# A change to a kernel

A Trainium2 kernel in raw Bass. Each change is traced through the code before it is run; then its result is given, and at the end why.

## The inputs

From the reference program:

~~~python
D_MODEL = 1024
BATCH = 1
SEQ = 128
DEPTH = 1
DEC_BATCH = 1
DEC_SEQ = 1024
PAST_LEN = 128
GRID_W = 64
D_MIX = D_MODEL
D_HY = D_MIX // 2
D_ML = D_MIX - D_HY
ML_HEADS = 4
ML_HD = D_ML // ML_HEADS
CHUNK = 128
HY_BANDS = 16
HY_EMB = 2 * HY_BANDS + 1
HY_FFN = 64
HY_DECAY_TARGET = 1e-2
HY_FAST_DECAY_PCT = 0.3
HY_SLOW_DECAY_PCT = 1.5
HY_MIN_DECAY = math.log(HY_DECAY_TARGET) / HY_SLOW_DECAY_PCT
HY_MAX_DECAY = math.log(HY_DECAY_TARGET) / HY_FAST_DECAY_PCT
D_FF = 2816
N_GATES = 4 * ML_HEADS
N_IN = 3 * D_HY + 4 * D_ML + N_GATES
N_MOD = 6 * D_MODEL
EPS = 1e-6
F32 = jnp.float32
kernel_name = 'hyena_mlstm_prefix_diffusion_step'
~~~

The reference program's inputs, by name, type and shape:

~~~text
x_prompt: float32 [1, 128, 1024]
x_sample: float32 [1, 1024, 1024]
state_mlstm_C: float32 [1, 1, 2, 4, 128, 128]
state_mlstm_n: float32 [1, 1, 2, 4, 128]
state_mlstm_m: float32 [1, 1, 2, 4]
c: float32 [1, 1024]
c_ctx: float32 [1024]
ada_w: float32 [1, 1024, 6144]
ada_b: float32 [1, 6144]
norm_mix_w: float32 [1, 1024]
w_in: float32 [1, 1024, 3600]
b_gate: float32 [1, 16]
hy_conv_w: float32 [1, 3, 1536]
hy_conv_b: float32 [1, 1536]
hy_filt_w1: float32 [1, 33, 64]
hy_filt_b1: float32 [1, 64]
hy_filt_w2: float32 [1, 64, 64]
hy_filt_b2: float32 [1, 64]
hy_filt_w3: float32 [1, 64, 64]
hy_filt_b3: float32 [1, 64]
hy_filt_w4: float32 [1, 64, 1024]
hy_freq: float32 [1, 64]
hy_bias: float32 [1, 512]
ml_conv_w: float32 [1, 3, 1024]
ml_conv_b: float32 [1, 1024]
ml_norm_w: float32 [1, 512]
w_out: float32 [1, 1024, 1024]
norm_ffn_w: float32 [1, 1024]
ffn_w_up: float32 [1, 1024, 5632]
ffn_conv_w: float32 [1, 3, 3, 5632]
ffn_conv_b: float32 [1, 5632]
ffn_w_down: float32 [1, 2816, 1024]
final_norm_w: float32 [1024]
~~~

## The kernel

This version passes the check below. Parts that the changes do not touch are left out, as marked.

~~~python
import math
from contextlib import ExitStack
import numpy as np
import concourse.bass as bass
from concourse import mybir
F32 = mybir.dt.float32
F32R = mybir.dt.float32r
ALU = mybir.AluOpType
ACT = mybir.ActivationFunctionType
P = 128
D = 1024
KD = D // P
# ... lines 13 to 55 left out
def constants():
# ... lines 57 to 92 left out
    return {n: np.ascontiguousarray(a, dtype=np.float32) for n, a in dict(
        k_z=zT, k_decay=decay, k_fwd=fwd_units, k_inv=inv_units, k_prompt=prompt,
        k_ident=ident, k_mask=mask, k_sel=sel, k_reset=reset).items()}
# ... lines 96 to 237 left out
def project_and_hyena(nc, io, mem, dram, x, h_hi, h_lo, stage, first_memory):
# ... lines 239 to 261 left out
    with Phase(nc, "proj") as ph:
# ... lines 263 to 268 left out
        zeros_set = ph.sem("zeros_set")
# ... lines 270 to 277 left out
        evac = ph.sem("product_copied")
# ... lines 279 to 306 left out
        finished = ph.sem("block_finished")
        y_out = ph.sem("y_out")
        step_sem = ph.sem("dve_step")
        w_out_in = ph.sem("w_out_in")
        w_out_hi = ph.sem("w_out_hi")
        G = io["w_in"][0, :, GOFF:GOFF + 16].rearrange("(k p) c -> p k c", p=P)
        gate_at = ((0, 0), (8, 32), (4, 64), (12, 96))
        NQ = QOFF // P
        units = W_IN_UNITS
        items = []
        for u, c0 in enumerate(units):
            if VOFF <= c0 < GOFF:
                items += [("tokens", g, u) for g in range(3)]
            else:
                items += [("block", c0 // P + b, u) for b in range(2)]
            if u == 0:
                items.append(("gates", 0, 0))
        def kind(n):
            what, b, u = items[n]
            if what != "block":
                return what
            return "x0" if b < CH else "x1" if b < 2 * CH else "hv" if b < NQ else "q" if b < NQ + 4 else "k"
        def count(n, *kinds):
            return sum(kind(i) in kinds for i in range(n + 1))
        CONV = ("x1", "hv", "x0", "q", "k")
        STORED = ("hv", "x0", "q", "k", "tokens")
        def first_item(u):
            return min(n for n, item in enumerate(items) if item[2] == u)
        def last_item(u):
            return max(n for n, item in enumerate(items) if item[2] == u and item[0] != "gates")
        def stage_of(n):
            return stage[:, (count(n, *STORED) - 1) % ST, :]
        def wait_stage_free(eng, n):
            s = count(n, *STORED) - 1
            if s >= ST:
                eng.wait_ge(stored[s % ST], 32 * (s // ST))
        def target(n):
            return x1[:, items[n][1] - CH, :] if kind(n) == "x1" else stage_of(n)
        def product_at(n):
            a = 3 * 512 * (n % 2) + P
            return flat[:, a:a + WT]
        def around(n):
            a = 3 * 512 * (n % 2) + P
            return flat[:, a - 1:a + WT + 1]
        def wait_slot(pe, n):
            if n >= 2:
                if kind(n - 2) in CONV:
                    pe.wait_ge(conved, count(n - 2, *CONV))
                else:
                    pe.wait_ge(evac, count(n - 2, "tokens", "gates"))
        def raw(u):
            return mem["w_raw"][:, 0, :]
        def split_at(u):
            return (u + 1) % 2
        def weights_ready(eng, u):
            if u:
                eng.wait_ge(w_lo_done, u)
        def lo_splitter(n):
            return "dve" if n % 3 == 2 else "pool"
        def wait_lo(eng, n):
            eng.wait_ge(lo_by[lo_splitter(n)], sum(lo_splitter(i) == lo_splitter(n) for i in range(n + 1)))
        def columns(a, g):
            return gathered(a) if g == 2 else a[:, PIECES[g][0]:PIECES[g][1]]
        def chunk(n):
            g = n // KD
            a = full[:, n % FULL, 0:P * len(GROUPS[g])]
            return a.rearrange("p (t c) -> p t c", c=P) if g == 2 else a
        def split_chunk_lo(eng, n):
            g, k = n // KD, n % KD
            eng.wait_ge(hi_done, n + 1)
            eng.tensor_tensor(columns(h_lo[:, k, :], g), chunk(n), columns(h_hi[:, k, :], g).bitcast(F32), ALU.subtract)\
               .then_inc(lo_by[lo_splitter(n)], 1)
        parts = {(10, 2): ("prompt", 0)}
        for c in range(CH):
            parts[6 + c, 2] = ("turn", c)
            parts[7 + c, 0] = ("turn_prompt", c)
        for r in range(8):
            parts[11 + r, 2] = ("sums", r)
        for g, place in enumerate(((21, 2), (22, 2), (23, 1), (24, 0), (24, 2), (25, 2), (26, 2), (27, 2), (28, 2))):
            parts[place] = ("back", g)
# ... lines 387 to 392 stand in the diff
            return stage_of(hv_items[c])
        def constant_raw(h):
            if h == 0:
                return mem["w_raw"][:, 1, 0:4 * P]
            return mem["w_raw"][:, 1, UNIT // 2 * ((h - 1) % 2):UNIT // 2 * ((h - 1) % 2) + UNIT // 2]
        def constant_width(h):
            return 4 * P if h == 0 else UNIT // 2
        def constant_loads(h):
            return 1 if h == 0 else 2 + (h - 1) // 4
        INVERSE = ((1, 2 * P), (0, UNIT), (1, UNIT))
        def by_two(a):
            return a[:].rearrange("p a c -> p (a c)").rearrange("p (t c) -> p t c", c=DH)
        blk = ph.block()
        @blk.sync
        def _(sp):
            sp.wait_ge(gw_zero, 2)
            for c, p in gate_at:
                with nc.allow_non_contiguous_dma(reason="16 gate columns"):
                    sp.dma_start(gw[:, :, p:p + 4], G[:, :, c:c + 4]).then_inc(gw_in, 16)
                    sp.dma_start(gb[p:p + 4, :], io["b_gate"][0, c:c + 4].rearrange("(c o) -> c o", o=1)).then_inc(gw_in, 16)
            def store(n):
                what, b, u = items[n]
                k, src = kind(n), stage_of(n)
                sem = stored[(count(n, *STORED) - 1) % ST]
                if k == "tokens":
                    sp.wait_ge(evac, count(n, "tokens", "gates"))
                    c0 = units[u]
                    name, off = ("v", c0 - VOFF) if c0 < OOFF else ("o", c0 - OOFF)
                    sp.dma_start(dram[name][3 * b:3 * b + 3, :, off:off + 256].rearrange("t p c -> p t c"),
                                 src[:, 0:768].rearrange("p (t c) -> p t c", c=256)).then_inc(sem, 32)
                    return
                if k == "hv":
                    sp.wait_ge(gated, count(n, "hv"))
                elif k == "x0":
                    sp.wait_ge(conved, count(n, *CONV))
                elif k == "q":
                    sp.wait_ge(silued, count(n, "q", "k"))
                else:
                    sp.wait_ge(scaled, count(n, "k"))
                dst = dram[k][b % CH]
                sp.dma_start(dst[:, 0:LS], src[:, 0:LS]).then_inc(sem, 16)
                sp.dma_start(dst[:, LS:T], src[:, PROMPT]).then_inc(sem, 16)
            def load_spectrum(kt):
                if kt < 0:
                    sp.wait_ge(gated, CH)
                    sp.dma_start(by_two(ks)[:, 0:2], dram["kt_prompt"]).then_inc(k_in, 16)
                else:
                    sp.wait_ge(folded, kt + 1)
                    sp.dma_start(ks[:], dram["kt"][kt]).then_inc(k_in, 16)
            def store_spectrum(kt):
                sp.wait_ge(folded, kt + 2)
                if kt < 0:
                    sp.dma_start(dram["yp"], by_two(vs)[:, 0:2]).then_inc(spectrum_out, 16)
                else:
                    sp.dma_start(dram["ys"][kt], cross[:]).then_inc(spectrum_out, 16)
            def load_inverse(e):
                if e:
                    sp.wait_ge(i_lo_done, e)
                else:
                    sp.wait_ge(c_lo_done, 9)
                if e == 0:
                    sp.dma_start(mem["w_raw"][:, 1, 0:2 * P], io["k_prompt"][:, 2 * P:4 * P]).then_inc(i_in, 16)
                else:
                    sp.dma_start(mem["w_raw"][:, 1, :], io["k_inv"][e - 1]).then_inc(i_in, 16)
            def load_y(g):
                if g == 0:
                    sp.wait_ge(sums_done, 9)
                    sp.wait_ge(spectrum_out, 16)
                    sp.dma_start(y_raw[:].rearrange("p (t c) -> p t c", c=DH), dram["yp"]).then_inc(y_in, 16)
                    return
                sp.wait_ge(spectrum_out, 16 * 5)
                sp.wait_ge(y_lo_done, g)
                p, c = (g - 1) // CH, (g - 1) % CH
                dst = y_raw[:].rearrange("p (k a c) -> p k a c", k=2, a=4)
                for kt in range(2):
                    src = dram["ys"][2 * kt + c // 2]
                    sp.dma_start(dst[:, kt], src[:, 4 * p:4 * p + 4, (c % 2) * P:(c % 2 + 1) * P]).then_inc(y_in, 16)
            def load_block(c):
                if c:
                    sp.wait_ge(finished, c)
                if c >= 2:
                    sp.wait_ge(y_out, 16 * (c - 1))
                for n in (hv_items[c], x0_items[c]):
                    s = count(n, *STORED) - 1
# ... lines 477 to 482 left out
            for n in range(len(items)):
                u = items[n][2]
# ... lines 485 to 532 left out
                if kind(n) in STORED:
# ... lines 534 to 536 left out
            total = count(len(items) - 1, *STORED)
# ... lines 538 to 540 left out
        def _(pool):
# ... lines 542 to 559 left out
            for n in range(len(items)):
                u = items[n][2]
                if n == 10:
                    split_constants_lo(0)
                if kind(n) == "k":
                    pool.wait_ge(silued, count(n, "q", "k"))
# ... lines 566 to 576 left out
        def _(pe):
# ... lines 578 to 589 left out
            def weights(n):
                u, c = items[n][2], P * (items[n][1] % 2)
# ... lines 592 to 595 left out
            pe.wait_ge(zeros_set, 4)
# ... lines 597 to 599 left out
                    for k in range(KD):
                        if n == 0:
                            wait_lo(pe, KD * i + k)
                        last = block_pieces(n, *weights(n), PIECES[i:i + 1], [k])
                        if i == 0:
                            norm_chunk(KD + KD * n + k)
                    if i == 2:
                        last.then_inc(product_done, 1)
            def turn(c):
                pe.wait_ge(gated, c + 1)
                if c:
                    pe.wait_ge(v_lo_done, 2 * c)
                for j in range(8):
                    s0 = j // 2 + 512 * (j % 2)
                    last = nc.tensor.transpose(ps[:, 6 + j // 4, (j % 4) * P:(j % 4 + 1) * P], hv_stage(c)[:, s0:s0 + 509:4],
                                               mem["ident"][:])
                last.then_inc(v_turned, 1)
            def turn_prompt(c):
                pe.wait_ge(v_lo_done, 2 * c + 1)
                nc.tensor.transpose(ps[:, 6, 0:P], hv_stage(c)[:, PROMPT], mem["ident"][:]).then_inc(v_turned, 1)
            def sums(h):
                pe.wait_ge(c_lo_done, h + 1)
                if h == 0:
                    pe.wait_ge(v_lo_done, 2 * CH)
                else:
                    pe.wait_ge(read, h)
                ch, cl = c_hi[:].rearrange("p (b k) -> p b k", k=P), c_lo[:].rearrange("p (b k) -> p b k", k=P)
                if h == 0:
                    for i in range(2):
                        last = product(nc, [ps[:, 6 + i, :]], lambda a: ch[:, i, :], lambda a: cl[:, i, :],
                                       lambda a, _: v_hi[:, NT - 1, :], lambda a, _: v_lo[:, NT - 1, :], range(1))
                    last.then_inc(sums_done, 1)
                    return
                sine, half = (h - 1) % 2, (h - 1) // 2 % 2
                on = slice(half * (DH // 2), (half + 1) * (DH // 2))
                for i in range(2):
                    for q in range(2):
                        r = residue(sine, i, q)
                        last = product(nc, [ps[:, 6 + i, q * (DH // 2):(q + 1) * (DH // 2)]], lambda t: ch[:, 2 * r + t, :],
                                       lambda t: cl[:, 2 * r + t, :], lambda t, _: v_hi[:, 2 * r + t, on],
                                       lambda t, _: v_lo[:, 2 * r + t, on], range(2))
                last.then_inc(sums_done, 1)
            def transform_back(g):
                pe.wait_ge(y_lo_done, g + 1)
                pe.wait_ge(i_lo_done, 1 if g == 0 else 2 if g <= CH else 3)
                if g == 0:
                    pe.wait_ge(read, 9)
                elif g >= 2:
                    if g - 2 <= CH:
                        pe.wait_ge(kept, g - 1)
                    else:
                        pe.wait_ge(finished, g - 2 - CH)
                if g == 0:
                    yh, yl = (a[:].rearrange("p (t c) -> p t c", c=DH) for a in (y_hi, y_lo))
                    for c in range(CH):
                        last = product(nc, [ps[:, 6, c * P:(c + 1) * P]], lambda t: yh[:, t, c * P:(c + 1) * P],
                                       lambda t: yl[:, t, c * P:(c + 1) * P], lambda t, _: i_hi[:, 1, t * P:(t + 1) * P],
                                       lambda t, _: i_lo[:, 1, t * P:(t + 1) * P], range(2))
                else:
                    yh, yl = (a[:].rearrange("p (k a c) -> p k a c", k=2, a=4) for a in (y_hi, y_lo))
                    slot = (g - 1) // CH
                    ch, cl = (a[:, slot, :].rearrange("p (r t c) -> p r t c", r=2, t=4) for a in (i_hi, i_lo))
                    pairs = [(a, kt) for a in range(2) for kt in range(2)]
                    for q in range(2):
                        last = product(nc, [ps[:, 6 + g % 2, 256 * q:256 * q + 256]], lambda t: yh[:, t[1], 2 * t[0] + q, :],
                                       lambda t: yl[:, t[1], 2 * t[0] + q, :], lambda t, _: ch[:, q, 2 * t[0] + t[1], :],
                                       lambda t, _: cl[:, q, 2 * t[0] + t[1], :], pairs)
                last.then_inc(back, 1)
            def convolution(n, i):
                what, j = part_at(n, i)
                if what == "turn":
                    turn(j)
                elif what == "turn_prompt":
                    turn_prompt(j)
                elif what == "prompt":
                    sums(0)
                elif what == "sums":
                    sums(j + 1)
                elif what == "back":
                    transform_back(j)
# ... lines 680 to 685 stand in the diff
                    continue
                weights_ready(pe, u)
                if what == "block":
                    block_pieces(n, *weights(n), PIECES, range(0, KD // 2))
                    convolution(n, 0)
                    block_pieces(n, *weights(n), PIECES, range(KD // 2, KD)).then_inc(product_done, 1)
                    convolution(n, 2)
                    continue
                wh, wl = cols(mem["w_hi"][:, split_at(u), :], 256), cols(mem["w_lo"][:, split_at(u), :], 256)
                for i in range(3):
                    a = P * (3 * b + i) + (GAP if 3 * b + i == NT - 1 else 0)
                    last = product(nc, [ps[:, 3 * (n % 2) + i, 0:256]], lambda k: h_hi[:, k, a:a + P], lambda k: h_lo[:, k, a:a + P],
                                   lambda k, _: wh[:, k, :], lambda k, _: wl[:, k, :], range(KD))
                    if i < 2:
                        convolution(n, i)
                last.then_inc(product_done, 1)
                convolution(n, 2)
        def taps_of(n):
            b = items[n][1]
            w, bias, width, j = ("hy_conv_w", "hy_conv_b", 12, b) if b < NQ else ("ml_conv_w", "ml_conv_b", 8, b - NQ)
            return [par[:, PA[w] + width * t + j:PA[w] + width * t + j + 1] for t in range(3)], par[:, PA[bias] + j:PA[bias] + j + 1]
        @blk.scalar
        def _(act):
            def split_unit_hi(u):
                if u >= 2:
                    act.wait_ge(loaded, 16 * (u - 1))
                nc.scalar.activation(mem["w_hi"][:, split_at(u), :], raw(u), ACT.Copy).then_inc(w_hi_done, 1)
            for n in range(CHUNKS):
                g, k = n // KD, n % KD
                act.wait_ge(full_done, n + 1)
                nc.scalar.activation(columns(h_hi[:, k, :], g), chunk(n), ACT.Copy).then_inc(hi_done, 1)
                if n == 13:
                    split_unit_hi(1)
            act.wait_ge(gw_in, 16 * 8)
            nc.scalar.activation(gh[:], gw[:], ACT.Copy).then_inc(gw_hi, 1)
            act.wait_ge(turned, CHUNKS)
            def split_constants_hi(h):
                act.wait_ge(c_in, 16 * constant_loads(h))
                if h:
                    act.wait_ge(sums_done, h)
                n = constant_width(h)
                nc.scalar.activation(c_hi[:, 0:n], constant_raw(h), ACT.Copy).then_inc(c_hi_done, 1)
            def split_inverse_hi(e):
                act.wait_ge(i_in, 16 * (e + 1))
                if e == 0:
                    act.wait_ge(sums_done, 9)
                    act.wait_ge(spectrum_out, 16 * 5)
                elif e >= 2:
                    act.wait_ge(back, 1 if e == 2 else 1 + CH)
                slot, n = INVERSE[e]
                nc.scalar.activation(i_hi[:, slot, 0:n], mem["w_raw"][:, 1, 0:n], ACT.Copy).then_inc(i_hi_done, 1)
            def split_y_hi(g):
                act.wait_ge(y_in, 16 if g == 0 else 16 + 32 * g)
                if g:
                    act.wait_ge(back, g)
                nc.scalar.activation(y_hi[:], y_raw[:], ACT.Copy).then_inc(y_hi_done, 1)
            def convolution(n, i):
                what, j = part_at(n, i)
                if what in ("turn", "turn_prompt"):
                    step = 2 * j + (what == "turn_prompt")
                    act.wait_ge(v_turned, step + 1)
                    cut = slice(j * P, (j + 1) * P)
                    if what == "turn":
                        src = ps[:, 6:8, :].rearrange("p b (t c) -> p (b t) c", c=P)
                        nc.scalar.activation(v_hi[:, 0:8, cut], src, ACT.Copy).then_inc(v_hi_done, 1)
                    else:
                        nc.scalar.activation(v_hi[:, 8, cut], ps[:, 6, 0:P], ACT.Copy).then_inc(v_hi_done, 1)
                        if j == CH - 1:
                            split_constants_hi(0)
                elif what == "prompt":
                    split_constants_hi(1)
                elif what == "sums":
                    act.wait_ge(sums_done, j + 2)
                    if j < 7:
                        split_constants_hi(j + 2)
                    if j % 2 == 0:
                        act.wait_ge(spectrum_out, 16 * (j // 2 + 1))
                    nc.scalar.activation(by_two(cross)[:, 2 * (j % 2) + 1, :], ps[:, 7, :], ACT.Copy).then_inc(odd, 1)
                elif what == "back":
                    act.wait_ge(back, j + 1)
                    if j == 0:
                        nc.scalar.activation(conv_p[:], ps[:, 6, :], ACT.Copy).then_inc(kept, 1)
                    elif j <= CH:
                        nc.scalar.activation(even[:, j - 1, :], ps[:, 6 + j % 2, :], ACT.Copy).then_inc(kept, 1)
                    if 1 <= j < 2 * CH:
                        split_y_hi(j + 1)
                if (n, i) == (20, 2):
                    split_inverse_hi(0)
                    split_y_hi(0)
                if (n, i) == (21, 2):
                    split_inverse_hi(1)
                    split_y_hi(1)
                if (n, i) == (23, 0):
                    split_inverse_hi(2)
            for n in range(len(items)):
                u = items[n][2]
                if items[n][0] == "block":
                    convolution(n, 0)
                elif items[n][0] == "tokens":
                    convolution(n, 0)
                    convolution(n, 1)
                act.wait_ge(product_done, n + 1)
                if n == last_item(u) and u + 2 < len(units):
                    next_unit = u + 2
                else:
                    next_unit = None
                k = kind(n)
                if k == "gates":
                    out = product_at(n)
                    nc.scalar.activation(mem["gates"][:, 0:LS], out[:, 0:LS], ACT.Identity, bias=gb[:, 0:1])
                    nc.scalar.activation(mem["gates"][:, LS:T], out[:, PROMPT], ACT.Identity, bias=gb[:, 0:1]).then_inc(evac, 1)
                elif k == "tokens":
                    wait_stage_free(act, n)
                    slot = ps[:, 3 * (n % 2):3 * (n % 2) + 3, 0:256]
                    nc.scalar.activation(stage_of(n)[:, 0:768].rearrange("p (t c) -> p t c", c=256), slot,
                                         ACT.Copy if units[u] < OOFF else ACT.Sigmoid).then_inc(evac, 1)
                else:
                    w, bias = taps_of(n)
                    if k != "x1":
                        wait_stage_free(act, n)
                    nc.scalar.activation(target(n), product_at(n), ACT.Identity, scale=w[1], bias=bias).then_inc(center_done, 1)
                    if k in ("q", "k"):
                        act.wait_ge(conved, count(n, *CONV))
                        nc.scalar.activation(stage_of(n), stage_of(n), ACT.Silu).then_inc(silued, 1)
                if next_unit is not None:
                    split_unit_hi(next_unit)
                convolution(n, 2)
                if n == len(items) - 2:
                    act.wait_ge(w_out_in, 32)
                    nc.scalar.activation(mem["w_hi"][:, 1, :], mem["w_raw"][:, 1, :], ACT.Copy).then_inc(w_out_hi, 1)
# ... lines 816 to 825 stand in the diff
                g, k = n // KD, n % KD
                dve.wait_ge(turned, n + 1)
                if n >= FULL:
                    wait_lo(dve, n - FULL)
                w = P * len(GROUPS[g])
                parts = ((0, w, 0),) if g < 2 else ((0, P, 0), (P, 2 * P, 1))
                for a, z, j in parts:
                    ins = nc.vector.tensor_scalar(full[:, n % FULL, a:z], ps[:, 6 + n % 2, a:z], mem["gain_mix"][:, k, j:j + 1],
                                                  mem["mod"][:, k, j:j + 1], ALU.mult, ALU.add)
                ins.then_inc(full_done, 1)
                if n >= 2 and lo_splitter(n - 2) == "dve":
                    split_chunk_lo(nc.vector, n - 2)
            split_chunk_lo(nc.vector, CHUNKS - 1)
            step = Chain(dve, step_sem)
            def prompt_products():
                dve.wait_ge(sums_done, 1)
                dve.wait_ge(k_in, 16)
                (ka, kb), t, v = (by_two(ks)[:, i, :] for i in range(2)), by_two(cross), by_two(vs)
                step.do(tt(t[:, 0], ps[:, 6, :], ka, ALU.mult))
                step.do(tt(t[:, 1], ps[:, 7, :], kb, ALU.mult))
                step.do(tt(t[:, 2], ps[:, 6, :], kb, ALU.mult))
                step.do(tt(t[:, 3], ps[:, 7, :], ka, ALU.mult))
                dve.sem_inc(read, 1)
                step.do(tt(v[:, 0], t[:, 0], t[:, 1], ALU.subtract))
                step.do(tt(v[:, 1], t[:, 2], t[:, 3], ALU.add))
                dve.sem_inc(folded, 1)
            def combine_sums(r):
                top, low = by_two(cross)[:, 2 * (r % 2), :], by_two(cross)[:, 2 * (r % 2) + 1, :]
                dve.wait_ge(odd, r + 1)
                step.do(tt(top, ps[:, 6, :], low, ALU.add))
                tt(low, ps[:, 6, :], low, ALU.subtract).then_inc(read, 1)
            def fold(r):
                at_ = r // 2
                dve.wait_ge(read, r + 2)
                if at_ == 0:
                    dve.wait_ge(spectrum_out, 16)
                butterflies(step, tt, vs[:], cross[:])
                dve.wait_ge(k_in, 16 * (at_ + 2))
                ka, kb, va, vb = ks[:, 0:4], ks[:, 4:8], vs[:, 0:4], vs[:, 4:8]
                t = cross
                step.do(tt(t[:, 0:4], vb, kb, ALU.mult))
                step.do(tt(t[:, 4:8], va, kb, ALU.mult))
                step.do(tt(va, va, ka, ALU.mult))
                step.do(tt(vb, vb, ka, ALU.mult))
                step.do(tt(t[:, 0:4], va, t[:, 0:4], ALU.subtract))
                step.do(tt(t[:, 4:8], vb, t[:, 4:8], ALU.add))
                first, second = t[:, 0:8:2], t[:, 1:8:2]
                step.do(tt(vs[:, 0:4], first, second, ALU.add))
                step.do(tt(vs[:, 4:8], first, second, ALU.subtract))
                a, b = vs[:, 0:3:2], vs[:, 1:8:6]
                step.do(tt(t[:, 0:3:2], a, b, ALU.add))
                step.do(tt(t[:, 1:4:2], a, b, ALU.subtract))
                a, b = vs[:, 4:7:2], vs[:, 3:6:2]
                step.do(tt(t[:, 4:8:3], a, b, ALU.add))
                step.do(tt(t[:, 5:7], a, b, ALU.subtract))
                dve.sem_inc(folded, 1)
            def split_inverse_lo(e):
                dve.wait_ge(i_hi_done, e + 1)
                slot, n = INVERSE[e]
                tt(i_lo[:, slot, 0:n], mem["w_raw"][:, 1, 0:n], i_hi[:, slot, 0:n].bitcast(F32), ALU.subtract).then_inc(i_lo_done, 1)
            def split_y_lo(g):
                dve.wait_ge(y_hi_done, g + 1)
                tt(y_lo[:], y_raw[:], y_hi[:].bitcast(F32), ALU.subtract).then_inc(y_lo_done, 1)
            def finish(c):
                gain, gain_p = mem["filter_gain"][:, c:c + 1], mem["filter_gain"][:, CH + c:CH + c + 1]
                dve.wait_ge(v_in, 32 * (c + 1))
                step.do(nc.vector.tensor_scalar_mul(value[:], value[:], par[:, PA["hy_bias"] + c:PA["hy_bias"] + c + 1]))
                dve.wait_ge(kept, 1 + CH)
                pairs = value[:, 0:LS].rearrange("p (v r) -> p r v", r=4)
                first, second = pairs[:, 0:3:2, :], pairs[:, 1:4:2, :]
                step.do(stt(out=first, in0=even[:, c, :].rearrange("p (r v) -> p r v", r=2), scalar=gain, in1=first,
                            op0=ALU.mult, op1=ALU.add))
                step.do(stt(out=value[:, LS:T], in0=conv_p[:, c * P:(c + 1) * P], scalar=gain_p, in1=value[:, LS:T],
                            op0=ALU.mult, op1=ALU.add))
                dve.wait_ge(back, 2 + CH + c)
                step.do(stt(out=second, in0=ps[:, 6 + (1 + CH + c) % 2, :].rearrange("p (r v) -> p r v", r=2), scalar=gain,
                            in1=second, op0=ALU.mult, op1=ALU.add))
                tt(x0[:, c % 2, :], value[:], x0[:, c % 2, :], ALU.mult).then_inc(finished, 1)
            def convolution(n, i):
                what, j = part_at(n, i)
                if what in ("turn", "turn_prompt"):
                    dve.wait_ge(v_hi_done, 2 * j + 1 + (what == "turn_prompt"))
                    cut = slice(j * P, (j + 1) * P)
                    if what == "turn":
                        src = ps[:, 6:8, :].rearrange("p b (t c) -> p (b t) c", c=P)
                        tt(v_lo[:, 0:8, cut], src, v_hi[:, 0:8, cut].bitcast(F32), ALU.subtract).then_inc(v_lo_done, 1)
                    else:
                        tt(v_lo[:, 8, cut], ps[:, 6, 0:P], v_hi[:, 8, cut].bitcast(F32), ALU.subtract).then_inc(v_lo_done, 1)
                elif what == "prompt":
                    prompt_products()
                elif what == "sums":
                    combine_sums(j)
                    if j % 2:
                        fold(j)
                elif what == "back":
                    if 1 <= j < 2 * CH:
                        split_y_lo(j + 1)
                    if j > CH:
                        finish(j - 1 - CH)
                if (n, i) == (20, 2):
                    split_inverse_lo(0)
                    split_y_lo(0)
                if (n, i) == (21, 2):
                    split_inverse_lo(1)
                    split_y_lo(1)
                if (n, i) == (23, 0):
# ... lines 932 to 937 stand in the diff
                if k == "tokens":
                    convolution(n, 1)
                    convolution(n, 2)
                    continue
                w, _ = taps_of(n)
                c = count(n, *CONV)
                dve.wait_ge(center_done, c)
                out, src = target(n), around(n)
                stt(out=out, in0=src[:, 0:WT], scalar=w[0], in1=out, op0=ALU.mult, op1=ALU.add).then_inc(tap_done, 1)
                dve.wait_ge(tap_done, c)
                stt(out=out, in0=src[:, 2:WT + 2], scalar=w[2], in1=out, op0=ALU.mult, op1=ALU.add).then_inc(conved, 1)
                if k == "hv":
                    dve.wait_ge(conved, c)
                    tt(out, out, x1[:, items[n][1] - 2 * CH, :], ALU.mult).then_inc(gated, 1)
                convolution(n, 2)
TWO_PI_PARTS = (6.28125, 0.0019350051879882812, 3.019916050561733e-07)
ROUND = 12582912.0
FW = DH + LP
def modulation_and_taps(nc, io, mem, k_hi, k_lo):
    PARTS, AW, RING = 24, 512, 4
    SIDES, TURN_AT = 4, (2, 7)
    BLOCKS = 6 * KD
    PIECE = FW // 2
    with Phase(nc, "filt") as ph:
        rows = ph.sb("rows", [P, 6, P])
        cond = ph.sb("cond", [P, KD, 2])
        ada = ph.sb("ada", [P, RING, UNIT])
        part_rows = ph.sb("part_rows", [P, 2, AW])
        wide = ph.sb("layer_w", [P, 3, P])
        w4 = ph.sb("w4", [P, 2 * DH])
        w4_pm = ph.sb("w4_pm", [P, 2, DH])
        vec = mem["par"][:, PA["filter_vec"]:PA["filter_vec"] + 4]
        h = ph.sb("h", [P, FW])
        h_hi = ph.sb("h_hi", [P, FW], F32R)
        h_lo = ph.sb("h_lo", [P, FW], F32R)
        w4_hi, w4_lo = k_hi[:, :, NT - 1, :], k_lo[:, :, NT - 1, :]
        summed = ph.sb("summed", [P, 2, 2, DH])
        largest = ph.sb("largest", [P, DH])
        decay = ph.sb("decay", [P, 2, DH])
        size = ph.sb("size", [P, 2, 2, DH])
        arg, turns = (size[:].rearrange("p a b c -> p (a b c)")[:, i * FW:(i + 1) * FW] for i in range(2))
        absum = ph.sb("absum", [P, 2, DH])
        norm = ph.sb("norm", [P, 2 * CH])
        zeroed = ph.sem("zeroed")
        wide_zero = ph.sem("layer_w_zeroed")
        ident_in = ph.sem("ident_in")
        rows_in = ph.sem("rows_in")
        rows1_in = ph.sem("rows1_in")
        mlp_in = ph.sem("mlp_inputs_in")
        w4_in = ph.sem("w4_in")
        decay_in = [ph.sem(f"decay_in{i}") for i in range(2)]
        ada_in = [ph.sem(f"ada_in{i}") for i in range(RING)]
        forward_in = [ph.sem(f"forward_in{i}") for i in range(2)]
        forward_hi = ph.sem("forward_hi")
        forward_lo = ph.sem("forward_lo")
        par_t = ph.sem("params_transposed")
        par_c = ph.sem("params_copied")
        cond_ready = ph.sem("conditions_ready")
        part_done = ph.sem("part_done")
        group_copied = ph.sem("group_copied")
        mod_turned = ph.sem("mod_transposed")
        mod_done = ph.sem("mod_done")
        rows_clear = ph.sem("part_rows_clear")
        mm = ph.sem("mlp_product")
        arg_done = ph.sem("arg_done")
        sin_done = ph.sem("sin_done")
        w4_done = ph.sem("w4_sums_done")
        w4_split = ph.sem("w4_split")
        h_split = ph.sem("h_split")
        product_done = ph.sem("w4_product")
        tapped = ph.sem("taps_done")
        edge = ph.sem("edge_done")
        k_hi_done = ph.sem("k_hi_done")
        k_lo_done = ph.sem("k_lo_done")
        sized = ph.sem("sizes_done")
        accumulated = ph.sem("sizes_accumulated")
        norm_mm = ph.sem("norm_product")
        step_sem = ph.sem("dve_step")
        ps, par = mem["psum"], mem["par"]
        ADA_BANK = 6
# ... lines 1018 to 1414 left out
def gate_rows(nc, io, mem, dram, col, wcb, mrow, q, k, kn, v, work, C):
    ps = mem["psum"]
    gates = mem["gates"]
    with Phase(nc, "rows") as ph:
# ... lines 1419 to 1483 left out
        def _(act):
            step = Chain(act, act_step)
            step.do(nc.scalar.activation(f, gates[ROWS:P, :], ACT.Copy))
            step.do(nc.scalar.activation(e, gates[ROWS:P, :], ACT.Abs))
# ... lines 1488 to 1511 left out
        def _(dve):
# ... lines 1513 to 1527 left out
            step.do(tt(g, gates[0:ROWS, :], b[:], ALU.subtract))
# ... lines 1529 to 1596 left out
        mem.update(mask=outer.sb("mask", [P, 2, P]))
# ... lines 1598 to 2076 left out
def feed_forward(nc, io, mem, x, h_hi, h_lo):
# ... lines 2078 to 2085 left out
    with Phase(nc, "mlp") as ph:
# ... lines 2087 to 2116 left out
        def unit(kind, i, half=0):
            return units.index((kind, i, half))
        def release(u):
            kind, i, half = units[u]
            if kind == "a":
                return up_done, 4 * i + 2
            if kind == "v":
                return up_done, 4 * i + 4
            return down_done, THIRDS * i + THIRDS // 2 * (half + 1)
        def load(sp, u):
            kind, i, half = units[u]
            if kind == "d":
                src = down[512 * i:512 * i + 512, 512 * half:512 * half + 512].rearrange("(j p) c -> p j c", p=P)
                dst = cols(w_raw, 512)
            elif kind == "e":
                src = down[256 * LAST:DFF, :].rearrange("(j p) c -> p j c", p=P)
                dst = cols(w_raw, D)
            else:
                c0 = 256 * i + (DFF if kind == "v" else 0)
# ... lines 2136 to 2417 left out
def build(nc, io):
    with ExitStack() as ctx:
        def sb(name, shape, dt=F32):
            return ctx.enter_context(nc.sbuf_tensor(name, shape, dt))
        mem = {"psum": ctx.enter_context(nc.psum_tensor("psum", [P, 8, 512], F32)),
               "par": sb("par", [P, NPAR]), "mod": sb("mod", [P, 48, 2]),
               "gain_mix": sb("gain_mix", [P, KD, 2]), "gain_ffn": sb("gain_ffn", [P, KD, 2]),
               "ident": sb("ident", [P, P]), "ones": sb("ones", [P, P]),
               "filter_gain": sb("filter_gain", [P, 2 * CH]),
               "w_raw": sb("w_raw", [P, 2, UNIT]), "w_hi": sb("w_hi", [P, 2, UNIT], F32R),
               "w_lo": sb("w_lo", [P, 2, UNIT], F32R)}
        dram = {n: nc.dram_tensor(f"scratch_{n}", shape, F32).ap() for n, shape in dict(
            x0=(CH, P, T), hv=(CH, P, T), q=(CH, P, T), k=(CH, P, T),
            v=(NT, P, DH), o=(NT, P, DH), y=(KD, P, T), scan_rows=(2, 2 * HEADS, T),
            kt=(4, P, 8, DH // 2), kt_prompt=(P, 2, DH), ys=(4, P, 8, DH // 2), yp=(P, 2, DH)).items()}
# ... lines 2433 to 2437 left out
        with Phase(nc, "front") as front:
            with Phase(nc, "head") as head:
# ... lines 2440 to 2443 left out
                mem["gates"] = front.sb("gates", [P, T], side="right")
# ... lines 2445 to 2454 left out
def kernel(**inputs):
# ... lines 2456 to 2458 left out
    arrays = {n: np.ascontiguousarray(a) for n, a in inputs.items()}
    arrays.update(constants())
    io = {n: nc.dram_tensor(n, a.shape, F32, kind="ExternalInput").ap() for n, a in arrays.items()}
    for n, shape in OUTS:
        io[n] = nc.dram_tensor(n, shape, F32, kind="ExternalOutput").ap()
# ... lines 2464 to 2466 left out
~~~

## The check

Each version is built for the chip and then run in the instruction-level simulator with its race detector on. The run must end, and the outputs must be finite and agree with the reference within bounds. A version can fail by a data race, a semaphore race, a deadlock, NaN or inf, wrong values, a read of memory that it has not written, or a refusal by the build. The simulator fills memory that was never written with NaN and refuses most reads of bytes that still belong to an earlier tile.

## Change 1, to the kernel above

~~~diff
--- before.py
+++ after.py
@@ -387,6 +387,8 @@
         hv_items = [n for n in range(len(items)) if kind(n) == "hv"]
         x0_items = [n for n in range(len(items)) if kind(n) == "x0"]
         assert hv_items == [5, 6, 7, 8] and kind(21) == "tokens" and kind(25) == "q"
+        last_token = max(n for n in range(len(items)) if kind(n) == "tokens")
+        TOKENS_END = (last_token - 1, last_token)
         def part_at(n, i):
             return parts.get((n, i), (None, 0))
         def hv_stage(c):
@@ -680,6 +682,8 @@
             for n in range(2, len(items)):
                 what, b, u = items[n]
                 wait_slot(pe, n)
+                if n - 2 in TOKENS_END:
+                    pe.wait_ge(zeros_set, 6 + 2 * (n - 1 - TOKENS_END[0] - 1))
                 if what == "gates":
                     pe.wait_ge(gw_lo, 1)
                     block_pieces(n, lambda k: gh[:, k, :], lambda k: gl[:, k, :], PIECES, range(KD)).then_inc(product_done, 1)
@@ -816,10 +820,12 @@
         @blk.vector
         def _(dve):
             tt, stt = nc.vector.tensor_tensor, nc.vector.scalar_tensor_tensor
-            for i in range(2):
+            def empty_ends(i):
                 a = 3 * 512 * i + P
                 nc.vector.memset(flat[:, a - 1:a], 0.0).then_inc(zeros_set, 1)
                 nc.vector.memset(flat[:, a + WT:a + WT + 1], 0.0).then_inc(zeros_set, 1)
+            for i in range(2):
+                empty_ends(i)
             for h in (h_hi, h_lo):
                 nc.vector.memset(h[:, :, LS:LS + GAP].bitcast(F32), 0.0).then_inc(zeros_set, 1)
             for n in range(CHUNKS):
@@ -932,6 +938,9 @@
                     split_inverse_lo(2)
             for n in range(len(items)):
                 k = kind(n)
+                if n - 1 in TOKENS_END:
+                    dve.wait_ge(evac, count(n - 1, "tokens", "gates"))
+                    empty_ends((n + 1) % 2)
                 if k == "gates":
                     continue
                 convolution(n, 0)
~~~

### Trace

1. The hunks.
 - Setup: `last_token` and `TOKENS_END = (last_token - 1, last_token)`; names only.
 - PE: for item n with n-2 in `TOKENS_END`, a wait on `zeros_set` for 6 + 2*(n - 1 - TOKENS_END[0] - 1).
 - DVE setup: the two edge memsets move into `empty_ends(i)`, still called for i = 0, 1.
 - DVE loop: when n-1 is in `TOKENS_END`, a wait on `evac`, then `empty_ends((n + 1) % 2)`. This writes two PSUM columns of a product slot and adds 2 to `zeros_set`.

2. Item numbers. `W_IN_UNITS` is left out. The assert gives hv at 5..8, tokens at 21, q at 25. Part (23, 1) runs only on a token item, so 23 is tokens. With 12 token items and four x0 items between 9 and 24, tokens are 13..24, q and k are 25..32, and `TOKENS_END` is (23, 24). This order is inferred, not printed.

3. Purpose and addresses. Slot i starts at a = 1536*i + 128. The memset at a-1 is column 127 of bank 3i; the one at a+WT follows the product. Token products write columns 0:256 of banks 3i..3i+2 and overwrite column 127, which q and k then read through `around(n)`. A fp32 DVE memset in PSUM is legal, and the columns stay in bounds.

4. Is the right slot cleared? DVE at n=24 clears (25)%2 = 1, the slot of item 23. At n=25 it clears 26%2 = 0, the slot of item 24. Both match. The `evac` wait covers ACT's read of that token product, and that read follows PE's `product_done`. The old users are finished.

5. Can it hang? DVE at n=24 needs evac of 23, which ACT issues after (23,1), whose DVE part has already been issued. At n=25 it needs evac of 24. DVE's part (24,2), `split_y_lo(5)`, already waits for `y_hi_done` 6, which ACT issues after that evac. PE's product 24 needs `y_lo_done` 4 from DVE's (23,1). No cycle appears.

6. Counts of `zeros_set`. Setup gives 4 from the ends and 2 from h_hi/h_lo: 6. DVE n=24 brings it to 8, n=25 to 10. PE n=25 waits for 6 + 2*(25-1-23-1) = 6, already met. PE n=26 waits for 6 + 2*1 = 8, which is the clearing of slot 1. PE uses slot 0 there, whose clearing ends at 10. Each wait is one clearing short.

7. Does another chain order item 25? Before it PE runs (24,2), `transform_back(4)`, with `y_lo_done` >= 5. That increment comes from `split_y_lo(4)` in DVE's (24,0), after the n=24 memsets on the same strict FIFO queue. Item 25 is covered despite the weak wait.

8. Does another chain order item 26? PE's (25,2) is `transform_back(5)`, which needs `y_lo_done` >= 6, issued by `split_y_lo(5)` in DVE's (24,2), before the n=25 memsets. `kept` >= 4 comes from ACT. `wait_slot` for 26 asks only for evac of 24, the same event that DVE waits for. PE's printed waits contain nothing later from DVE; the body of `weights_ready` is `w_lo_done`, whose producer is not shown. So the memsets of banks 0 and 2 and PE's writes of banks 0..2 for item 26 have no printed order.

9. Do bytes overlap? The product occupies a..a+WT-1, the memsets a-1 and a+WT, so bytes are disjoint and values would survive. The Trainium skill's PSUM page says that a TensorE write and a VectorE write in the same bank and quadrant collide even at disjoint columns, and tells kernels to guard by bank. All quadrants are involved. In time, PE still has `transform_back(5)` to run after the release, so an actual overlap is unlikely; a detector of ordering would still report it.

10. DVE's own read of column 127 for item 26: the wait on `tap_done` of item 25 belongs to a later DVE instruction than the memset, so the write precedes that read. No second fault here.

11. Weighing. Slot choice, progress and values hold. The wait at item 26 is for 8 where the memset of its slot finishes at 10, which leaves a bank-level conflict on slot 0. It depends on the inferred item order and on the detector judging banks by order instead of by time. The forecast is a data race, with a sizeable chance that it goes unreported.

Verdict before the run: it fails with a data race (chance of passing: 42 in 100).

### Result

The version failed with a data race.

~~~text
PsumBankConflict: PSUM bank conflict (core 0): PE WRITE(psum) and the earlier DVE WRITE(psum) both use PSUM bank 0, partitions 0-31, and nothing orders them: the earlier instruction is DVE instruction #332 and engine PE is only synchronized with DVE instructions through #331.
Prior Instruction I-5419 : DVE Memset wait:S[proj_product_copied]>=13 out=[dt.float32@psum_set+127:[[4096, 128], [1, 1]]] mode=Const constant=0  update:S[proj_zeros_set]++1
Current Instruction I-4141 :  PE Matmult wait:S[proj_weights_lo]>=10 out=[dt.float32@psum_set+128:[[4096, 128], [1, 384]]] in=[dt.float32r@head_big_hi_set:[[9248, 128], [1, 384]], dt.float32r@w_hi_set+2176:[[4096, 128], [1, 128]]] start_tensor_calc=True stop_tensor_calc=False tile_size=(128, 128) tile_position=(0, 0) 
~~~

## Trying a fix

Steps 6 and 8 found it: PE's wait is one clearing short. The message's DVE Memset at psum+127, waiting for 13 evacuations, is slot 0's clearing; the Matmult at psum+128 is item 26's. Synchronization through #331 stops before #332. Item 26 must wait for 10, item 25 for 8.

~~~diff
--- before.py
+++ after.py
@@ -684,5 +684,5 @@
                 wait_slot(pe, n)
                 if n - 2 in TOKENS_END:
-                    pe.wait_ge(zeros_set, 6 + 2 * (n - 1 - TOKENS_END[0] - 1))
+                    pe.wait_ge(zeros_set, 6 + 2 * (n - 1 - TOKENS_END[0]))
                 if what == "gates":
                     pe.wait_ge(gw_lo, 1)
~~~

Items 25 and 26 now wait for 8 and 10, the totals after both memsets of their own slots, so bank 0 is ordered. The same waits reach DVE's edge reads through the product and center semaphores. The risk is a deadlock: the last clearing needs only evac of item 24 and DVE's part (24,2), fed by PE's (24,2), all before item 26. No cycle appears; left-out lines keep some doubt. Chance of passing: 92 in 100.

The patched version passed the check.

The pass confirms that waits of 8 and 10 close the bank conflict on slot 0 without a deadlock; the patched version was not run on a chip. The patch cures the fault and keeps the whole change. It gives up only the freedom of item 26's product to start before its slot is cleared. For item 25 the wait repeats an order that step 7 already found.

## Why change 1 failed

The rule that decides the case is in the message: a PE write and an earlier DVE write that use one PSUM bank on the same partitions must be ordered, even at different columns. Before the change DVE cleared the edges only during setup, and `pe.wait_ge(zeros_set, 4)` covered all four clearings.

The Trainium skill's PSUM page says that such writes in one bank and quadrant collide on a chip if they overlap in time. PE still has `transform_back(5)` to run after its wait for `y_lo_done` >= 6, so an actual overlap is unlikely but not excluded (not run).

The trace in hindsight. The forecast was right, by the real cause; steps 6 and 8 decided it. Step 2 inferred the item order, and the message's count of 13 fits it: twelve token items and one gates item through item 24. Step 8 left open the producer of `w_lo_done`; the matmul carries `S[proj_weights_lo]>=10`, by its name that wait, and is still unordered, so that wait does not help. The doubt in step 11 whether the detector judges banks by order is settled: it does. The remark in step 9 that an overlap in time is unlikely stays an estimate. The patched version's pass bears out the count of step 6.

To carry over. When a PSUM write is added between two uses of a product slot, compute the semaphore value after that slot's own last write and compare it with the value that the next TensorE writer awaits, counting by bank and quadrant even where the columns differ. A wait that falls short leaves a bank conflict only where no other chain orders the two writes; at item 25 `y_lo_done` does.
